# A change to a kernel

A Trainium2 kernel in Tile. Each change is traced through the code before it is run; then its result is given, and at the end why.

## The inputs

From the reference program:

~~~python
D_MODEL = 1024
BATCH = 1
SEQ = 512
DEPTH = 2
CONV_CH = 512
N_HEADS = 8
HEAD_DIM = 64
ATTN_CH = N_HEADS * HEAD_DIM
D_MIX = CONV_CH + ATTN_CH
D_IN = 2 * CONV_CH + 3 * ATTN_CH
CONV_K = 31
GRID_W = 64
WIN_R = 8
WIN_C = 16
Q_CB = 16
N_CB = GRID_W // Q_CB
BAND_C = Q_CB + WIN_C
D_FF = 2816
N_EXPERTS = 8
TOP_K = 2
D_FF_EXPERT = 3584
MOE_BLK = 128
N_DENSE = (DEPTH + 1) // 2
N_MOE = DEPTH // 2
D_PLE = 256
LN_EPS = 1e-5
DEEPNORM_ALPHA = (2.0 * DEPTH) ** 0.25
DEEPNORM_BETA = (8.0 * DEPTH) ** -0.25
kernel_name = "hybrid_conformer_natten_moe_deepnorm_encoder"
_drawn_inputs = setup_inputs
def setup_inputs(seed: int = 0) -> dict:
    key = jax.random.key(seed)
    ks = jax.random.split(key, 32)
    f32 = jnp.float32
    nrm = lambda k, shape, s: jax.random.normal(k, shape, f32) * s
    gain = lambda k, shape: 1.0 + 0.02 * jax.random.normal(k, shape, f32)
    return {
        "x": jax.random.normal(ks[0], (BATCH, SEQ, D_MODEL), f32),
        "p": jax.random.normal(ks[1], (DEPTH, BATCH, SEQ, D_PLE), f32),
        "ln_in_g": gain(ks[2], (D_MODEL,)),
        "ln_in_b": nrm(ks[3], (D_MODEL,), 0.02),
        "w_in": nrm(ks[4], (DEPTH, D_MODEL, D_IN), D_MODEL ** -0.5),
        "b_in": nrm(ks[5], (DEPTH, D_IN), 0.02),
        "conv_w": nrm(ks[6], (DEPTH, CONV_K, CONV_CH), CONV_K ** -0.5),
        "conv_b": nrm(ks[7], (DEPTH, CONV_CH), 0.02),
        "conv_ln_g": gain(ks[8], (DEPTH, CONV_CH)),
        "conv_ln_b": nrm(ks[9], (DEPTH, CONV_CH), 0.02),
        "rpb": nrm(ks[10], (DEPTH, N_HEADS, 2 * WIN_R - 1, 2 * WIN_C - 1), 0.02),
        "w_out": nrm(ks[11], (DEPTH, D_MIX, D_MODEL), D_MIX ** -0.5 * DEEPNORM_BETA),
        "b_out": nrm(ks[12], (DEPTH, D_MODEL), 0.02),
        "ln1_g": gain(ks[13], (DEPTH, D_MODEL)),
        "ln1_b": nrm(ks[14], (DEPTH, D_MODEL), 0.02),
        "ffn_w1": nrm(ks[15], (N_DENSE, D_MODEL, D_FF), D_MODEL ** -0.5),
        "ffn_w3": nrm(ks[16], (N_DENSE, D_MODEL, D_FF), D_MODEL ** -0.5),
        "ffn_w2": nrm(ks[17], (N_DENSE, D_FF, D_MODEL), D_FF ** -0.5 * DEEPNORM_BETA),
        "w_router": nrm(ks[18], (N_MOE, D_MODEL, N_EXPERTS), D_MODEL ** -0.5),
        "moe_w1": nrm(ks[19], (N_MOE, N_EXPERTS, D_MODEL, D_FF_EXPERT), D_MODEL ** -0.5),
        "moe_w3": nrm(ks[20], (N_MOE, N_EXPERTS, D_MODEL, D_FF_EXPERT), D_MODEL ** -0.5),
        "moe_w2": nrm(ks[21], (N_MOE, N_EXPERTS, D_FF_EXPERT, D_MODEL), D_FF_EXPERT ** -0.5 * DEEPNORM_BETA),
        "ple_w": nrm(ks[22], (DEPTH, D_PLE, D_MODEL), D_PLE ** -0.5 * DEEPNORM_BETA),
        "ple_gate_w": nrm(ks[23], (DEPTH, D_MODEL, D_MODEL), D_MODEL ** -0.5),
        "ple_gate_b": nrm(ks[24], (DEPTH, D_MODEL), 0.02),
        "ln2_g": gain(ks[25], (DEPTH, D_MODEL)),
        "ln2_b": nrm(ks[26], (DEPTH, D_MODEL), 0.02),
    }
def setup_inputs(seed=0):
    import zlib
    import numpy as np
    out = dict(_drawn_inputs(seed))
    spreads = {}
    factors = {'b_in': 6.306,
     'conv_b': 4.451,
     'conv_ln_g': 4.884,
     'conv_ln_b': 6.48,
     'rpb': 52.245,
     'ple_gate_b': 24.908,
     'b_out': 3.021}
    for name, (base, spread) in spreads.items():
        noise = np.random.default_rng([zlib.crc32(name.encode()), seed]).standard_normal(out[name].shape)
        drawn = base * np.exp(spread * noise) if base else spread * noise
        out[name] = __import__('jax').numpy.asarray(drawn.astype(out[name].dtype))
    for name, factor in factors.items():
        out[name] = (out[name] * factor).astype(out[name].dtype)
    return out
~~~

## The kernel

This version passes the check below. Parts that the changes do not touch are left out, as marked.

~~~python
from contextlib import ExitStack
import numpy as np
import concourse.bass as bass
import concourse.tile as tile
from concourse import mybir
from concourse._compat import with_exitstack
from concourse.masks import make_identity
F32 = mybir.dt.float32
F32R = mybir.dt.float32r
F16 = mybir.dt.float16
I32 = mybir.dt.int32
U32 = mybir.dt.uint32
AF = mybir.ActivationFunctionType
OP = mybir.AluOpType
AX = mybir.AxisListType
PSUM = bass.MemoryType.PSUM
DRAM = bass.MemoryType.DRAM
P = 128
T = 512
TB = T // P
D = 1024
KD = D // P
DEPTH = 2
CH = 512
CB = CH // P
NH = 8
KW = 31
GW = 64
ROWS = T // GW
QC = 16
BAND = 32
NCB = GW // QC
BAND0 = [min(max(j * QC - 8, 0), GW - BAND) for j in range(NCB)]
DFF = 2816
FB = DFF // P
DPLE = 256
NE = 8
FE = 3584
EPS = 1e-5
ALPHA = (2.0 * DEPTH) ** 0.25
NEG = -1.0e30
C_BIN, C_CW, C_CB, C_CG, C_CLB, C_L1G, C_L1B, C_L2G, C_L2B, C_N = 0, 20, 144, 148, 152, 156, 164, 172, 180, 188
RANKS = (0, 1, 2, 3, 7, 6, 5, 4)
LEVELS = (tuple(range(128, 513, 32)), (128, 160, 192, 256, 320, 384, 448, 512), (64, 128, 160, 192, 256, 352), (64, 128, 160, 192, 256),
          (64, 96, 128), (64, 96, 128, 160), (64, 96, 128, 160, 192), (64, 96, 128, 160, 192, 256))
NL = max(len(l) for l in LEVELS)
NB = max(len(l) for l in LEVELS[4:])
def _possible(p, a, b):
    low = LEVELS[p][a - 1] + 1 if a else 0
    low = max(low, LEVELS[4 + p][b - 1] + 1 if b else 0)
    if p == 0:
        low = max(low, 2 * T // NE)
    need = LEVELS[4 + p][b - 1] + 1 if b else 0
    return low <= LEVELS[p][a] and (p + 1) * low + (NE - 2 * p - 1) * need <= 2 * T and (p > 0 or low + (NE - 1) * LEVELS[p][a] >= 2 * T)
@with_exitstack
def encoder_kernel(ctx: ExitStack, tc: tile.TileContext, A: dict, out: bass.AP, dbg=None):
    nc = tc.nc
    dbg = dbg or {}
    stop = dbg.get("stop", "")
    const = ctx.enter_context(tc.tile_pool(name="const", bufs=1))
    small = ctx.enter_context(tc.tile_pool(name="small", bufs=4))
    res = ctx.enter_context(tc.tile_pool(name="res", bufs=1))
    wraw = ctx.enter_context(tc.tile_pool(name="wraw", bufs=3))
    mpool = ctx.enter_context(tc.tile_pool(name="mpool", bufs=2))
    psum = ctx.enter_context(tc.tile_pool(name="psum", bufs=6, space=PSUM))
    dram = ctx.enter_context(tc.tile_pool(name="dram", bufs=1, space=DRAM))
    def mm_tile(shape=None):
        return psum.tile(shape or [P, 512], F32, tag="mm", name="mm", bufs=6)
    def tp_tile(shape=None):
        return psum.tile(shape or [P, 4, P], F32, tag="tp", name="tp", bufs=2)
    R = [res.tile([P, D], F32, name=f"R{t}") for t in range(TB)]
    cols = const.tile([P, DEPTH * C_N + 16], F32, name="cols")
    nc.scalar.dma_start(cols, A["cols"])
    def load_x(tb):
        nc.sync.dma_start(R[tb], A["x"][0, tb * P:(tb + 1) * P, :])
    load_x(0)
    ident = const.tile([P, P], F32, name="ident")
    make_identity(nc, ident)
    onesm = const.tile([P, P], F32, name="onesm")
    nc.vector.memset(onesm, 1.0 / CH)
    neghalf = const.tile([P, 4], F32, name="neghalf")
    nc.gpsimd.memset(neghalf, -0.5)
    def col(i, base, k=0):
        c = i * C_N + base + k
        return cols[:, c:c + 1]
    def bcast_row(dst, row):
        n = row.shape[-1]
        nc.sync.dma_start(dst, bass.AP(tensor=row.tensor, offset=row.offset, ap=[[0, P], [1, n]]))
    def split(hi, lo, src, eng=None):
        nc.scalar.activation(hi, src, AF.Copy)
        (eng or nc.vector).tensor_tensor(lo, src, hi.bitcast(F32), op=OP.subtract)
    def mm3(o, lh, ll, rh, rl, start, stop):
        nc.tensor.matmul(o, lhsT=lh, rhs=rh, start=start, stop=False)
        nc.tensor.matmul(o, lhsT=lh, rhs=rl, start=False, stop=False)
        nc.tensor.matmul(o, lhsT=ll, rhs=rh, start=False, stop=stop)
    dense = ExitStack()
    whl = dense.enter_context(tc.tile_pool(name="whl", bufs=3))
    tpool = dense.enter_context(tc.tile_pool(name="tpool", bufs=2))
    def hunit():
        return tpool.tile([P, 2, 4, T], F32R, tag="T", name="T")
    def unit():
        return mpool.tile([P, 2, 4, T], F32R, tag="M", name="M")
    def kslice(w, r0, nk, c0, n):
        return w[r0:r0 + nk * P, c0:c0 + n].rearrange("(k p) c -> p k c", p=P)
    class Stream:
        def __init__(self):
            self.specs, self.ready = [], []
        def add(self, a, b, *pieces):
            self.specs.append((a, b, pieces))
        def issue(self, eng=None, hi_eng=None):
            if not self.specs:
                return
            hi, lo = whl.tile([P, 2048], F32R, tag="hi", name="hi"), whl.tile([P, 2048], F32R, tag="lo", name="lo")
            w, low = self.load(self.specs.pop(0), hi, lo, hi_eng)
            self.ready.append(w)
            if eng is False:
                return low
            low(eng)
        def load(self, spec, hi, lo, hi_eng=None):
            a, b, pieces = spec
            raw = wraw.tile([P, 2048], F32, tag="raw", name="raw")[:, :a * b].rearrange("p (a b) -> p a b", b=b)
# ... lines 122 to 127 left out
            else:
                hi_eng.tensor_copy(hi, raw)
            def low(eng=None, part=slice(None)):
                (eng or nc.vector).tensor_tensor(lo[:, part], raw[:, part], hi[:, part].bitcast(F32), op=OP.subtract)
            return (hi, lo), low
        def next(self):
            return self.ready.pop(0)
    st = Stream()
    FG = ((0, 8), (8, 8), (16, 6))
# ... lines 137 to 156 left out
    class LayerNorm:
        def __init__(self, work, gcol, bcol, hT, bufs=3, full=2):
            self.work, self.gcol, self.bcol, self.hT, self.xn, self.st, self.bufs, self.full = work, gcol, bcol, hT, {}, {}, bufs, full
        def stats(self, tb):
            x = R[tb]
            s6 = small.tile([P, 2, 6], F32, name="s6")
            for h in range(2):
                nc.vector.bn_stats(s6[:, h], x[:, h * 512:(h + 1) * 512])
            mv = small.tile([P, 2], F32, name="mv")
            nc.vector.bn_aggr(mv, s6)
            ve = small.tile([P, 1], F32, name="ve")
            nc.vector.tensor_scalar(ve, mv[:, 1:2], EPS, None, op0=OP.add)
            rs = small.tile([P, 1], F32, name="rs")
            nc.gpsimd.tensor_tensor(rs, ve, neghalf[:, :1], op=OP.pow)
            nm = small.tile([P, 1], F32, name="nmr")
            nc.gpsimd.tensor_scalar(nm, mv[:, 0:1], -1.0, rs, op0=OP.mult, op1=OP.mult)
            self.st[tb] = rs, nm
        def apply(self, tb):
            rs, nm = self.st.pop(tb)
            xn = self.work.tile([P, D], F32, name="xn", tag="w4k", bufs=self.bufs)
            nc.scalar.activation(xn, R[tb], AF.Identity, scale=rs, bias=nm)
            self.xn[tb] = xn
        def rows(self, g, b, extra=None):
            self.rg = self.work.tile([P, D], F32, name="rg", tag="rg", bufs=1)
            self.rb = self.work.tile([P, D], F32, name="rb", tag="rb", bufs=1)
            bcast_row(self.rg, g)
            bcast_row(self.rb, b)
            if extra is not None:
                bo = self.work.tile([P, D], F32, name="bo", tag="bo", bufs=1)
                bcast_row(bo, extra)
                nc.gpsimd.tensor_scalar(self.rg, self.rg, ALPHA, 0.0, op0=OP.mult, op1=OP.add)
                nc.gpsimd.tensor_scalar(self.rb, self.rb, ALPHA, 0.0, op0=OP.mult, op1=OP.add)
                nc.gpsimd.tensor_tensor(self.rb, self.rb, bo, op=OP.add)
        def update(self, tb):
            nc.gpsimd.tensor_tensor(R[tb], self.xn[tb], self.rg, op=OP.mult)
            nc.gpsimd.tensor_tensor(R[tb], R[tb], self.rb, op=OP.add)
        def turn(self, tb, nxt=None):
# ... lines 194 to 201 left out
            for h in range(2):
                full = self.work.tile([P, 4, P], F32, name="full", tag="w2k", bufs=self.full)
# ... lines 204 to 212 left out
    def tok_block(ps, tb, un, k0, nk, w, start, stop):
        uh, ul = un[:, 0], un[:, 1]
        ts = slice(tb * P, (tb + 1) * P)
        for k in range(nk):
            mm3(ps, uh[:, k0 + k, ts], ul[:, k0 + k, ts], w[0][:, k], w[1][:, k], start and k == 0, stop and k == nk - 1)
    def pair_chunks():
        a, b = st.next(), st.next()
        return a, b
    def half_blocks(hT, done, before={}, eng=None):
        pss = [mm_tile() for _ in range(TB)]
        for h in range(2):
# ... lines 224 to 233 left out
    def value_blocks(hT, w, within, after):
        pss = []
        for tb in range(TB):
            ps = mm_tile()
            for h in range(2):
                tok_block(ps, tb, hT[h], 0, 4, w[h], h == 0, h == 1)
                (after if h else within).get(tb, lambda: None)()
            pss.append(ps)
        return pss
    def proj_phase(i, hT, vps):
        with ExitStack() as es:
            ap = es.enter_context(tc.tile_pool(name=f"attn{i}", bufs=1))
            vd = dram.tile([T, CH], F32, name=f"vd{i}")
            vb = ap.tile([P, CH], F32, name="vb", tag="u", bufs=3)
            bcast_row(vb, A["b_in"][i, 2048:2560])
            for tb in range(TB):
                vt = ap.tile([P, CH], F32, name="vt", tag="w2k", bufs=4)
                nc.vector.tensor_tensor(vt, vps[tb], vb, op=OP.add)
                nc.sync.dma_start(vd[tb * P:(tb + 1) * P, :], vt)
            hbias = ap.tile([P, 8], F32, name="hbias")
            nc.vector.tensor_scalar(hbias, cols[:, i * C_N:i * C_N + 8], 0.5, None, op0=OP.mult)
            acc = [ap.tile([P, T], F32, name=f"acc{c}") for c in range(CB)]
            acc2 = ap.tile([P, T], F32, name="part3")
# ... lines 257 to 261 left out
            def load_v(hp):
                v = ap.tile([P, NCB, 2, P], F32, name="v", bufs=2)
                for j in range(NCB):
                    for ih in range(2):
                        src = vd[:, :].rearrange("(r c) n -> r c n", c=GW)[ih * 4:ih * 4 + 4, BAND0[j]:BAND0[j] + BAND, hp * P:(hp + 1) * P]
                        nc.sync.dma_start(v[:, j, ih], src)
                vb_hp[hp] = v
            class Tile:
                pass
            def load_bias(t):
                t.E = ap.tile([P, 2, 256], F32, name="E", bufs=2)
                nc.sync.dma_start(t.E, A["bias"][i, t.hp, t.j])
            def stage_a(t):
# ... lines 275 to 277 left out
                t.S = ap.tile([P, 2, 256], F32, name="S", bufs=3)
                mx = small.tile([P, 2], F32, name="mx")
                sm = small.tile([P, 2], F32, name="sm")
# ... lines 281 to 287 left out
                nm = small.tile([P, 2], F32, name="nm")
# ... lines 289 to 292 left out
            def stage_b(t):
                pt = tp_tile()
                for s in range(2):
                    for ih in range(2):
                        nc.tensor.transpose(pt[:, 2 * s + ih], t.S[:, s, ih * P:(ih + 1) * P], ident)
                t.pT = ap.tile([P, 4, P], F32, name="pT", bufs=2)
                nc.scalar.activation(t.pT, pt, AF.Copy)
                t.rc = small.tile([P, 2], F32, name="rc")
                nc.vector.reciprocal(t.rc, t.sm)
            def stage_c(t):
                po = mm_tile([P, 2, 64])
                for s in range(2):
                    for ih in range(2):
                        nc.tensor.matmul(po[:, s], lhsT=t.pT[:, 2 * s + ih], rhs=vb_hp[t.hp][:, t.j, ih, s * 64:(s + 1) * 64],
                                         start=ih == 0, stop=ih == 1)
                t.o = ap.tile([P, 2, 64], F32, name="o", bufs=2)
                nc.vector.tensor_tensor(t.o, po, t.rc[:, :, None].to_broadcast([P, 2, 64]), op=OP.mult)
            def stage_d(t):
                pt = tp_tile([P, P])
                nc.tensor.transpose(pt, t.o.rearrange("p a b -> p (a b)"), ident)
                pv = pt.rearrange("p (r c) -> p r c", c=QC)
                mh = ma_h[:, t.hp].rearrange("p (r c) -> p r c", c=GW)[:, :, t.j * QC:(t.j + 1) * QC]
                ml = ma_l[:, t.hp].rearrange("p (r c) -> p r c", c=GW)[:, :, t.j * QC:(t.j + 1) * QC]
                nc.scalar.activation(mh, pv, AF.Copy)
                nc.vector.tensor_tensor(ml, pv, mh.bitcast(F32), op=OP.subtract)
            def slot(main=None, light=False):
                for t in list(pipe):
                    t.age += 1
# ... lines 321 to 335 left out
                if ready:
# ... lines 337 to 340 left out
                    if ready:
                        load_bias(ready[0])
            def hblock(w, c0, evac):
                o = mm_tile()
                def half(h):
                    def f():
                        th, tl = hT[h][:, 0], hT[h][:, 1]
                        for q in range(4):
                            k = 4 * h + q
                            mm3(o, w[0][:, k, c0:c0 + P], w[1][:, k, c0:c0 + P], th[:, q], tl[:, q], k == 0, k == KD - 1)
                        if h:
                            evac(o)
                    return f
                for h in range(2):
                    slot(half(h), light=c0 == 0)
            def glu(cb):
                w = st.next()
                st.issue(nc.gpsimd)
                at = ap.tile([P, T], F32, name="at", tag="w2k", bufs=4)
                tg = ap.tile([P, T], F32, name="tg", tag="w2k", bufs=4)
                u = ap.tile([P, T + 30], F32, name="u", tag="u", bufs=3)
# ... lines 362 to 369 left out
                def tap_v(t):
                    nc.vector.scalar_tensor_tensor(out=y, in0=u[:, t:t + T], scalar=cw(t), in1=y, op0=OP.mult, op1=OP.add)
                def tap_p(t, y):
                    tm = ap.tile([P, T], F32, name="tm", tag="w2k", bufs=4)
                    nc.scalar.activation(tm, u[:, t:t + T], AF.Copy, scale=cw(t))
                    nc.gpsimd.tensor_tensor(y, y, tm, op=OP.add)
# ... lines 376 to 382 left out
            def qkproj(hp):
# ... lines 384 to 386 left out
                q = ap.tile([P, T], F32, name="q", bufs=1)
                k = ap.tile([P, T], F32, name="k", bufs=1)
# ... lines 389 to 404 left out
            def part(ch, tbs, hps):
                def f():
                    for tb in tbs:
                        if pso[ch][tb] is None:
                            pso[ch][tb] = mm_tile()
                        ts = slice(tb * P, (tb + 1) * P)
                        for hp in hps:
                            mm3(pso[ch][tb], ma_h[:, hp, ts], ma_l[:, hp, ts], wo[ch][0][:, hp], wo[ch][1][:, hp], hp == 0, False)
                return f
# ... lines 414 to 427 left out
            for cb in range(CB):
                nc.vector.tensor_tensor(acc[cb], acc[cb], pm, op=OP.subtract)
                sq = ap.tile([P, T], F32, name="sq", tag="w2k", bufs=4)
# ... lines 431 to 438 left out
            ve = small.tile([P, 4], F32, name="ve4")
            nc.vector.tensor_scalar(ve, pvr, EPS, None, op0=OP.add)
            rs = small.tile([P, 4], F32, name="rs4")
# ... lines 442 to 462 left out
            def attn_block(tb):
                part(1, (tb,), range(4))()
            def conv_block(tb):
                tok_block(pso[1][tb], tb, mixc, 0, 4, wc, False, True)
                add_res(1, tb, pso[1][tb])
        return attn_block, conv_block
    def add_res(ch, tb, ps):
        x = R[tb][:, ch * 512:(ch + 1) * 512]
        nc.vector.tensor_tensor(x, x, ps, op=OP.add)
    class Ple:
        def __init__(self, work, i, hT, bufs):
            self.work, self.i, self.hT = work, i, hT
            pr = work.tile([P, TB, DPLE], F32, name="pr", tag="w4k", bufs=bufs)
            nc.sync.dma_start(pr, A["p"][i, 0].rearrange("(t p) c -> p t c", p=P))
            self.u = work.tile([P, 2, 4, T], F32R, name="U", tag="U", bufs=1)
            self.pT, self.wp = self.u[:, :, 0:2], self.u[:, :, 2:4]
            for k in range(2):
                pt = tp_tile()
                for tb in range(TB):
                    nc.tensor.transpose(pt[:, tb], pr[:, tb, k * P:(k + 1) * P], ident)
                v = pt.rearrange("p a b -> p (a b)")
                nc.scalar.activation(self.pT[:, 0, k], v, AF.Copy)
                nc.vector.tensor_tensor(self.pT[:, 1, k], v, self.pT[:, 0, k].bitcast(F32), op=OP.subtract)
            self.gb = work.tile([P, D], F32, name="gb", tag="bo", bufs=1)
            bcast_row(self.gb, A["ple_gate_b"][i])
        def half(self, ch):
            raw = wraw.tile([P, 2048], F32, tag="raw", name="raw")[:, :1024].rearrange("p (a b) -> p a b", b=512)
            nc.sync.dma_start(raw, kslice(A["ple_w"][self.i], 0, 2, ch * 512, 512))
            split(self.wp[:, 0], self.wp[:, 1], raw)
        def emb(self, tb):
            ts = slice(tb * P, (tb + 1) * P)
            pp = mm_tile()
            for k in range(2):
                mm3(pp, self.pT[:, 0, k, ts], self.pT[:, 1, k, ts], self.wp[:, 0, k], self.wp[:, 1, k], k == 0, k == 1)
            self.pp[tb] = pp
        def done(self, ch):
            cs = slice(ch * 512, (ch + 1) * 512)
            self.pp = {}
            def f(tb, ps):
                if tb not in self.pp:
                    self.emb(tb)
                z = self.work.tile([P, 512], F32, name="z", tag="w2k", bufs=2)
                nc.vector.tensor_tensor(z, ps, self.gb[:, cs], op=OP.add)
                nc.scalar.activation(z, z, AF.Sigmoid)
                nc.vector.tensor_tensor(z, z, self.pp[tb], op=OP.mult)
                nc.vector.scalar_tensor_tensor(out=R[tb][:, cs], in0=R[tb][:, cs], scalar=ALPHA, in1=z, op0=OP.mult, op1=OP.add)
            return f
    def ffn(work, hT):
        for g, (f0, nf) in enumerate(FG):
            gs = [unit() for _ in range((nf + 3) // 4)]
            for f in range(f0, f0 + nf):
# ... lines 514 to 525 left out
                s1 = work.tile([P, T], F32, name="s1", tag="w2k", bufs=2)
# ... lines 527 to 530 left out
            for ch in range(2):
                if f0 == 16 and ch == 1:
                    break
                if f0 == 16:
                    u = work.tile([P, 2, 4, T], F32R, name="U", tag="U", bufs=1)
# ... lines 536 to 548 left out
        def block(tb):
            ps = mm_tile()
            tok_block(ps, tb, gs[0], 0, 4, w[0], True, False)
            tok_block(ps, tb, gs[1], 0, 2, w[1], False, True)
            add_res(1, tb, ps)
        return block, first
    def dump():
        for tb in range(TB):
            nc.sync.dma_start(out[tb * P:(tb + 1) * P, :], R[tb])
    slot = const.tile([P, TB, NE], F32, name="slot")
    gates = const.tile([P, TB, NE, 2], F16, name="gates")
    dest = const.tile([P, TB, 2], I32, name="dest")
    arm = const.tile([P, NE], I32, name="arm")
    first = const.tile([P, NE], I32, name="first")
    order = const.tile([P, NE], I32, name="order")
    ydram = dram.tile([4 * T, D], F32, name="ydram")
    WS, XS, GS = 1024.0, 16.0, 1024.0
    class Route:
        def __init__(self, rt):
            self.rt = rt
            self.iota8 = self.tile("iota8", NE)
            nc.gpsimd.iota(self.iota8, pattern=[[1, NE]], base=0, channel_multiplier=0, allow_small_or_imprecise_dtypes=True)
            self.before, self.ones = self.tile("before", P), self.tile("ones", P)
            nc.gpsimd.memset(self.before, 1.0)
            nc.gpsimd.affine_select(out=self.before, in_=self.before, pattern=[[1, P]], compare_op=OP.is_gt, fill=0.0, base=0, channel_multiplier=-1)
            nc.gpsimd.memset(self.ones, 1.0)
            self.wr = self.tile("wr", KD, NE)
            nc.sync.dma_start(self.wr.rearrange("p k e -> p (k e)"), A["router"])
            self.levels = self.tile("levels", 2 * NE * NL + NE)
            nc.sync.dma_start(self.levels, A["levels"])
        def tile(self, name, *shape):
            return self.rt.tile([P, *shape], F32, name=name)
        def choice(self, hT):
# ... lines 582 to 588 left out
            ls, v8, f8 = self.tile("ls", TB, NE), self.tile("v8", TB, 8), self.tile("f8", TB, 8)
            i8 = self.rt.tile([P, TB, 8], U32, name="i8")
# ... lines 591 to 595 left out
            self.oh = oh = self.tile("oh", TB, 2, NE)
            wide = [P, TB, 2, NE]
            nc.vector.tensor_tensor(oh, self.iota8[:, None, None, :].to_broadcast(wide), f8[:, :, :2, None].to_broadcast(wide), op=OP.is_equal)
            self.sel = self.tile("sel", TB, NE)
            nc.vector.tensor_tensor(self.sel, oh[:, :, 0], oh[:, :, 1], op=OP.add)
            ed, es = self.tile("ed", TB, 2), self.tile("es", TB, 1)
# ... lines 602 to 604 left out
        def places(self):
# ... lines 606 to 611 left out
            pos = self.tile("pos", TB + 1, NE)
            nc.vector.tensor_copy(pos, pp)
            cnt, pos = pos[:, TB], pos[:, :TB]
            key, oh8, rank = self.tile("key", NE), self.tile("oh8", NE, NE), self.tile("rank", NE)
# ... lines 616 to 620 left out
            pm = self.tile("pm", TB, NE, NE)
            def permute(dst, src, back=False):
                nc.vector.tensor_tensor(pm[:, 0], oh8.rearrange("p r e -> p e r") if back else oh8, across(src), op=OP.mult)
                nc.vector.tensor_reduce(dst, pm[:, 0], axis=AX.X, op=OP.add)
            def permute4(dst, src):
                wide = [P, TB, NE, NE]
                nc.vector.tensor_tensor(pm, oh8[:, None].to_broadcast(wide), src[:, :, None, :].to_broadcast(wide), op=OP.mult)
                nc.vector.tensor_reduce(dst, pm, axis=AX.X, op=OP.add)
            cr, orf = self.tile("cr", NE), self.tile("orf", NE)
# ... lines 630 to 632 left out
            gt, af, pad = self.tile("gt", NE, NL), self.tile("af", NE), self.tile("pad", NE)
            th, wd = (self.levels[:, q * NE * NL:(q + 1) * NE * NL].rearrange("p (e l) -> p e l", l=NL) for q in range(2))
            nc.vector.tensor_tensor(gt, cr[:, :, None].to_broadcast([P, NE, NL]), th, op=OP.is_gt)
            nc.vector.tensor_reduce(af, gt, axis=AX.X, op=OP.add)
            nc.vector.scalar_tensor_tensor(out=af[:, :4], in0=af[:, :4], scalar=float(NB), in1=af[:, 4:], op0=OP.mult, op1=OP.add)
            nc.vector.tensor_scalar(af[:, :4], af[:, :4], -float(NB + 1), None, op0=OP.add)
            nc.vector.tensor_copy(arm, af)
            sl = self.tile("sl", TB, NE)
            nc.vector.scalar_tensor_tensor(out=sl, in0=pos, scalar=1.0, in1=self.sel, op0=OP.add, op1=OP.mult)
            permute4(slot, sl)
            nc.vector.tensor_scalar(slot, slot, -1.0, None, op0=OP.add)
            er, g2 = self.tile("er", TB, 1), self.tile("g2", TB, 2, NE)
            nc.vector.tensor_reduce(self.es[:, :, 0], self.ed, axis=AX.X, op=OP.add)
            nc.vector.reciprocal(er, self.es)
            nc.vector.scalar_tensor_tensor(out=self.ed, in0=self.ed, scalar=GS, in1=er.to_broadcast([P, TB, 2]), op0=OP.mult, op1=OP.mult)
            nc.vector.tensor_tensor(g2, self.oh, self.ed[:, :, :, None].to_broadcast([P, TB, 2, NE]), op=OP.mult)
            nc.vector.tensor_tensor(sl, g2[:, :, 0], g2[:, :, 1], op=OP.add)
            gp = self.tile("gp", TB, NE)
# ... lines 651 to 655 left out
            start, base, df = self.tile("start", NE), self.tile("base", NE), self.tile("df", TB, 2)
# ... lines 657 to 665 left out
    def state16(un, tb):
        h16 = un.rearrange("p a b c -> p (a b c)").bitcast(F16).rearrange("p (s t d) -> p s t d", s=2, t=TB)
        hi, lo = h16[:, 0, tb], h16[:, 1, tb]
        nc.scalar.activation(hi, R[tb], AF.Copy, scale=XS)
        nc.vector.scalar_tensor_tensor(out=lo, in0=R[tb], scalar=XS, in1=hi, op0=OP.mult, op1=OP.subtract)
        return h16
    def moe(mo, h16):
        nf = FE // P
        iota = mo.tile([P, T], F16, name="iota")
        nc.gpsimd.iota(iota, pattern=[[1, T]], base=0, channel_multiplier=0, allow_small_or_imprecise_dtypes=True)
        more = unit().rearrange("p a b c -> p a (b c)").bitcast(F32)
        SP, POOL = mybir.EngineType.SP, mybir.EngineType.Pool
        class Expert:
            def __init__(self, r, n):
                self.r, self.n = r, n
            def specs(self):
                e = bass.ds(exps[self.r], 1)
                for f in range(nf):
                    yield KD, A["w13"][e, f]
                for d in range(4):
                    for q in range(4):
                        yield 7, A["w2"][e, 4 * d + q]
            def slots(self, S):
                n, self.S = self.n, S
                for tb in range(TB):
                    nc.vector.tensor_scalar(self.S[:, tb], iota[:, :n], slot[:, tb, self.r:self.r + 1], None, op0=OP.is_equal)
            def gather(self, X):
                n, S, self.X = self.n, self.S, X
                g = min(KD, 1 << ((512 // n).bit_length() - 1))
                for s in range(2):
                    for k0 in range(0, KD, g):
                        px = mm_tile([P, g, n])
                        for k in range(g):
                            for tb in range(TB):
                                nc.tensor.matmul(px[:, k], lhsT=h16[:, s, tb, (k0 + k) * P:(k0 + k + 1) * P], rhs=S[:, tb],
                                                 start=tb == 0, stop=tb == TB - 1)
                        if s == 0:
                            nc.scalar.activation(X[:, s, k0:k0 + g], px, AF.Copy)
                        else:
                            nc.vector.tensor_copy(X[:, s, k0:k0 + g], px)
            def weights(self):
                n = self.n
                self.gc = mo.tile([P, 4], F32, name="gc", bufs=4)
                pg = tp_tile([P, 4, 2])
                cuts = [(b, min(P, n - b)) for b in range(0, n, P)]
                for b, m in cuts:
                    for tb in range(TB):
                        nc.tensor.matmul(pg[:m, b // P], lhsT=self.S[:, tb, b:b + m], rhs=gates[:, tb, self.r], start=tb == 0, stop=tb == TB - 1)
                for b, m in cuts:
                    nc.vector.tensor_reduce(self.gc[:m, b // P:b // P + 1], pg[:m, b // P], axis=AX.X, op=OP.add)
            def mmf(self, o, w, k, c, x, start, stop):
                cs = slice(c * P, (c + 1) * P)
                nc.tensor.matmul(o, lhsT=w[0][:, k, cs], rhs=x[0], start=start, stop=False)
                nc.tensor.matmul(o, lhsT=w[0][:, k, cs], rhs=x[1], start=False, stop=False)
                nc.tensor.matmul(o, lhsT=w[1][:, k, cs], rhs=x[0], start=False, stop=stop)
            def step(self, j, w):
                n, X, G = self.n, self.X, self.G
                if j < nf:
                    ps = [mm_tile([P, n]) for _ in range(2)]
                    for c in range(2):
                        for k in range(KD):
                            self.mmf(ps[c], w, k, c, (X[:, 0, k], X[:, 1, k]), k == 0, k == KD - 1)
                    sil = mo.tile([P, T], F32, name="sil", bufs=2)[:, :n]
                    def gated():
                        nc.scalar.activation(sil, ps[0], AF.Silu, scale=1.0 / (WS * XS))
                        nc.vector.scalar_tensor_tensor(out=sil, in0=ps[1], scalar=1.0 / WS, in1=sil, op0=OP.mult, op1=OP.mult)
                    def after():
                        nc.scalar.activation(G[:, 0, j], sil, AF.Copy)
                        nc.gpsimd.tensor_tensor(G[:, 1, j], sil, G[:, 0, j], op=OP.subtract)
                    return [gated, after]
                d, q = divmod(j - nf, 4)
                if q == 0:
                    self.ps = [mm_tile([P, n]) for _ in range(2)]
                ps = self.ps
                for c in range(2):
                    for k in range(7):
                        f = 7 * q + k
                        self.mmf(ps[c], w, k, c, (G[:, 0, f], G[:, 1, f]), f == 0, f == nf - 1)
                if q < 3:
                    return []
                yT = []
                def after():
                    for c in range(2):
                        y = mo.tile([P, T], F32, name="yT", bufs=4)[:, :n]
                        nc.scalar.activation(y, ps[c], AF.Copy, scale=1.0 / (WS * XS * GS))
                        yT.append(y)
                def rows(b):
                    m = min(P, n - b)
                    pt = tp_tile([P, 256])
                    for c in range(2):
                        nc.tensor.transpose(pt[:m, c * P:(c + 1) * P], yT[c][:, b:b + m], ident)
                    Y = mo.tile([P, 256], F32, name="Y", bufs=4)
                    nc.vector.tensor_scalar(Y[:m], pt[:m], self.gc[:m, b // P:b // P + 1], None, op0=OP.mult)
                    eng, row = (nc.sync, rows_sp) if self.r % 4 == 3 and d == 3 else (nc.gpsimd, rowv)
                    eng.dma_start(ydram[bass.ds(row[self.r] + b, m), d * 256:(d + 1) * 256], Y[:m])
                return [after] + [lambda b=b: rows(b) for b in range(0, n, P)]
        def group(*xs):
            if not xs:
                return
            nt = sum(x.n for x in xs)
            todo, js = [], [list(x.specs()) for x in xs]
            for j in range(len(js[0])):
                for x, sp in zip(xs, js):
                    todo.append((x, j) + sp[j])
            ready, count = [], [0]
            def issue():
                if not todo:
                    return
                x, j, a, src = todo.pop(0)
                m = count[0] % 5
                count[0] += 1
                raw = (wraw.tile([P, 2048], F32, tag="raw", name="raw") if m < 3 else more[:, m - 3])[:, :a * 256]
                nc.sync.dma_start(raw, src.rearrange("e p n -> p (e n)"))
                hi = mo.tile([P, 2048], F16, name="whi", bufs=3)[:, :a * 256]
                lo = mo.tile([P, 2048], F16, name="wlo", bufs=3)[:, :a * 256]
                nc.scalar.activation(hi, raw, AF.Copy, scale=WS)
                nc.vector.scalar_tensor_tensor(out=lo, in0=raw, scalar=WS, in1=hi, op0=OP.mult, op1=OP.subtract)
                ready.append((x, j, [v.rearrange("p (a b) -> p a b", b=256) for v in (hi, lo)]))
            S = mo.tile([P, TB, nt], F16, name="S")
            b = 0
            for x in xs:
                x.slots(S[:, :, b:b + x.n])
                b += x.n
            issue()
            X = mo.tile([P, 2, KD, nt], F16, name="X")
            G = mo.tile([P, 2, nf, nt], F16, name="G")
            b = 0
            for x in xs:
                x.G = G[:, :, :, b:b + x.n]
                x.gather(X[:, :, :, b:b + x.n])
                b += x.n
            issue()
            for x in xs:
                x.weights()
            late = []
            while ready:
                issue()
                x, j, w = ready.pop(0)
                now = x.step(j, w)
                if late:
                    late.pop(0)()
                if now:
                    now.pop(0)()
                late += now
            for f in late:
                f()
        exps = [nc.values_load(order[0:1, r:r + 1], engines=[SP], min_val=0, max_val=NE - 1) for r in range(NE)]
        rowv = [nc.values_load(first[0:1, r:r + 1], engines=[POOL], min_val=0, max_val=3 * T) for r in range(NE)]
        rows_sp = {r: nc.values_load(first[0:1, r:r + 1], engines=[SP], min_val=0, max_val=3 * T) for r in (3, 7)}
        for p in range(4):
            v = nc.values_load(arm[0:1, p:p + 1], min_val=0, max_val=len(LEVELS[p]) * NB - 1)
            for i, _ in enumerate(tc.Switch(v, len(LEVELS[p]) * NB)):
                a, b = divmod(i, NB)
                if b < len(LEVELS[4 + p]) and _possible(p, a, b) and ("only" not in dbg or (p, a, b) in dbg["only"]):
                    group(Expert(p, LEVELS[p][a]), Expert(4 + p, LEVELS[4 + p][b]))
    def finish(work):
        gb = wraw.tile([P, 2048], F32, tag="raw", name="raw")
        gr, br = gb[:, :D], gb[:, D:]
        bcast_row(gr, A["ln2_g"][1])
        bcast_row(br, A["ln2_b"][1])
        for t2 in range(0, TB, 2):
            for s in range(2):
                for tb in (t2, t2 + 1):
                    nc.gpsimd.indirect_dma_start(out=R[tb], out_offset=None, in_=ydram[:, :],
                                                 in_offset=bass.IndirectOffsetOnAxis(ap=dest[:, tb, s:s + 1], axis=0), compute_op=OP.add)
        ln = LayerNorm(work, None, None, None, bufs=4)
        for tb in range(TB + 1):
            if tb < TB:
                ln.stats(tb)
                ln.apply(tb)
                if tb == 2:
                    nc.gpsimd.tensor_tensor(ln.xn[1], ln.xn[1], gr, op=OP.mult)
            if tb:
                x = ln.xn[tb - 1]
                if tb != 2:
                    nc.vector.tensor_tensor(x, x, gr, op=OP.mult)
                nc.vector.tensor_tensor(x, x, br, op=OP.add)
                nc.sync.dma_start(out[(tb - 1) * P:tb * P, :], x)
    dense.enter_context(tc.manual_schedule())
    hT = [hunit(), hunit()]
    with tc.tile_pool(name="ln0", bufs=1) as work:
# ... lines 847 to 850 left out
        low = st.issue(False, hi_eng=nc.vector)
# ... lines 852 to 859 left out
        def third():
            ln.stats(3)
            ln.turn(2, 3)
            ln.rows(A["ln_in_g"], A["ln_in_b"], A["b_out"][0])
        def rest():
            st.issue()
            for tb in range(TB):
                ln.update(tb)
        def second():
            ln.turn(1)
            ln.stats(2)
            ln.apply(2)
        vps = value_blocks(hT, pair_chunks(), {0: second, 1: third, 2: lambda: ln.turn(3)}, {2: rest, 3: st.issue})
    for i in range(DEPTH):
        moe_layer = i % 2 == 1
        attn_block, conv_block = proj_phase(i, hT, vps)
        with tc.tile_pool(name=f"mid{i}", bufs=1) as work:
# ... lines 877 to 902 left out
            def third():
                ln.turn(TB - 1)
                ple.emb(1)
            def placed(tb, ps):
                if moe_layer:
                    h16[0] = state16(h16[1], tb)
                done(tb, ps)
                if moe_layer and tb == 0:
                    rt.choice(hT)
                if moe_layer and tb == 2:
                    rt.places()
# ... lines 914 to 917 left out
            if i == 0:
                zero = work.tile([P, D], F32, name="xn", tag="w4k", bufs=4)
# ... lines 920 to 934 left out
                def rest():
                    ln.turn(TB - 1)
                    for tb in range(TB):
                        ln.update(tb)
                    st.issue()
# ... lines 940 to 948 left out
    with tc.manual_schedule():
        with tc.tile_pool(name="moe", bufs=1) as mo:
            moe(mo, h16[0])
        with tc.tile_pool(name="fin", bufs=1) as work:
            finish(work)
def _cols(x, n):
    return np.ascontiguousarray(x.reshape(n, P).T)
def _host(inputs):
# ... lines 957 to 969 left out
    a = {"cols": np.ascontiguousarray(np.concatenate(parts, axis=1)),
         "levels": np.tile(np.concatenate([levels.ravel(), np.array(RANKS, np.float32)]), (P, 1))}
# ... lines 972 to 998 left out
_RAW = ["x", "p", "ln_in_g", "ln_in_b", "w_in", "b_in", "w_out", "b_out", "ln1_g", "ln1_b", "ffn_w1", "ffn_w3", "ffn_w2",
        "ple_w", "ple_gate_w", "ple_gate_b", "ln2_g", "ln2_b"]
def kernel(**inputs):
# ... lines 1002 to 1006 left out
    aps = {n: nc.dram_tensor(f"in_{n}_dram", a.shape, mybir.dt.from_np(a.dtype), kind="ExternalInput").ap()
           for n, a in host.items()}
    o = nc.dram_tensor("out_0_dram", (1, T, D), F32, kind="ExternalOutput").ap()
# ... lines 1010 to 1014 left out
~~~

## The check

Each version is built for the chip and then run in the instruction-level simulator with its race detector on. The run must end, and the outputs must be finite and agree with the reference within bounds. A version can fail by a data race, a semaphore race, a deadlock, NaN or inf, wrong values, a read of memory that it has not written, or a refusal by the build. The simulator fills memory that was never written with NaN and refuses most reads of bytes that still belong to an earlier tile. Tile gives a tile its slot at its first write; tiles of one tag take their slots in the order in which the code first writes them, while other ready work may be reordered; a deadlock over slots is found when the kernel is built.

## Change 1, to the kernel above

~~~diff
--- before.py
+++ after.py
@@ -40,18 +40,23 @@
 ALPHA = (2.0 * DEPTH) ** 0.25
 NEG = -1.0e30
 C_BIN, C_CW, C_CB, C_CG, C_CLB, C_L1G, C_L1B, C_L2G, C_L2B, C_N = 0, 20, 144, 148, 152, 156, 164, 172, 180, 188
-RANKS = (0, 1, 2, 3, 7, 6, 5, 4)
-LEVELS = (tuple(range(128, 513, 32)), (128, 160, 192, 256, 320, 384, 448, 512), (64, 128, 160, 192, 256, 352), (64, 128, 160, 192, 256),
-          (64, 96, 128), (64, 96, 128, 160), (64, 96, 128, 160, 192), (64, 96, 128, 160, 192, 256))
+RANKS = (0, 1, 2, 7, 6, 5, 4, 3)
+LEVELS = ((128, 160, 192, 224, 256, 288, 320, 352, 384, 416, 448, 480, 512), (128, 160, 176, 192, 224, 256, 320, 384, 448, 512),
+          (64, 96, 128, 144, 160, 176, 192, 256, 352), (64, 96, 128), (64, 96, 128, 160), (64, 108, 136, 176), (64, 96, 128, 160, 208), (64, 96, 128, 160, 192, 256))
+NCH = 44
+UNITS = ((0, 3, 0, 15), (0, 4, 15, 28), (0, 5, 28, 44), (1, 6, 0, 44), (2, 7, 0, 44))
 NL = max(len(l) for l in LEVELS)
-NB = max(len(l) for l in LEVELS[4:])
-def _possible(p, a, b):
-    low = LEVELS[p][a - 1] + 1 if a else 0
-    low = max(low, LEVELS[4 + p][b - 1] + 1 if b else 0)
-    if p == 0:
-        low = max(low, 2 * T // NE)
-    need = LEVELS[4 + p][b - 1] + 1 if b else 0
-    return low <= LEVELS[p][a] and (p + 1) * low + (NE - 2 * p - 1) * need <= 2 * T and (p > 0 or low + (NE - 1) * LEVELS[p][a] >= 2 * T)
+NB = max(len(l) for l in LEVELS[3:])
+def _possible(u, a, b):
+    i, j = UNITS[u][:2]
+    la, lb = LEVELS[i], LEVELS[j]
+    i, j = RANKS[i], RANKS[j]
+    low_j = lb[b - 1] + 1 if b else 0
+    low_i = max(low_j, la[a - 1] + 1 if a else 0)
+    most = i * T + (j - i) * la[a] + (NE - j) * min(la[a], lb[b])
+    return low_i <= la[a] and (i + 1) * low_i + (j - i) * low_j <= 2 * T <= most
+NT = max(LEVELS[u[0]][a] + LEVELS[u[1]][b] for n, u in enumerate(UNITS) for a in range(len(LEVELS[u[0]])) for b in range(len(LEVELS[u[1]]))
+         if _possible(n, a, b))
 @with_exitstack
 def encoder_kernel(ctx: ExitStack, tc: tile.TileContext, A: dict, out: bass.AP, dbg=None):
     nc = tc.nc
@@ -634,8 +639,10 @@
             th, wd = (self.levels[:, q * NE * NL:(q + 1) * NE * NL].rearrange("p (e l) -> p e l", l=NL) for q in range(2))
             nc.vector.tensor_tensor(gt, cr[:, :, None].to_broadcast([P, NE, NL]), th, op=OP.is_gt)
             nc.vector.tensor_reduce(af, gt, axis=AX.X, op=OP.add)
-            nc.vector.scalar_tensor_tensor(out=af[:, :4], in0=af[:, :4], scalar=float(NB), in1=af[:, 4:], op0=OP.mult, op1=OP.add)
-            nc.vector.tensor_scalar(af[:, :4], af[:, :4], -float(NB + 1), None, op0=OP.add)
+            for u0, nu, i, ni in ((3, 3, 0, 1), (6, 2, 1, 2)):
+                nc.vector.scalar_tensor_tensor(out=af[:, u0:u0 + nu], in0=af[:, i:i + ni].to_broadcast([P, nu]), scalar=float(NB), in1=af[:, u0:u0 + nu],
+                                               op0=OP.mult, op1=OP.add)
+            nc.vector.tensor_scalar(af[:, 3:], af[:, 3:], -float(NB + 1), None, op0=OP.add)
             nc.vector.tensor_copy(arm, af)
             sl = self.tile("sl", TB, NE)
             nc.vector.scalar_tensor_tensor(out=sl, in0=pos, scalar=1.0, in1=self.sel, op0=OP.add, op1=OP.mult)
@@ -676,21 +683,17 @@
         more = unit().rearrange("p a b c -> p a (b c)").bitcast(F32)
         SP, POOL = mybir.EngineType.SP, mybir.EngineType.Pool
         class Expert:
-            def __init__(self, r, n):
+            def __init__(self, r, n, b, S):
                 self.r, self.n = r, n
+                self.S = S[:, :, :n]
+                self.X = X_all[:, 2 * KD * b:2 * KD * (b + n)].rearrange("p (s k n) -> p s k n", s=2, n=n)
+                self.G = G_all[:, 2 * nf * b:2 * nf * (b + n)].rearrange("p (s k n) -> p s k n", s=2, n=n)
+                self.gc = gcs[:, r]
             def specs(self):
                 e = bass.ds(exps[self.r], 1)
-                for f in range(nf):
-                    yield KD, A["w13"][e, f]
-                for d in range(4):
-                    for q in range(4):
-                        yield 7, A["w2"][e, 4 * d + q]
-            def slots(self, S):
-                n, self.S = self.n, S
-                for tb in range(TB):
-                    nc.vector.tensor_scalar(self.S[:, tb], iota[:, :n], slot[:, tb, self.r:self.r + 1], None, op0=OP.is_equal)
-            def gather(self, X):
-                n, S, self.X = self.n, self.S, X
+                return [(KD, A["w13"][e, f]) for f in range(nf)] + [(7, A["w2"][e, c]) for c in range(NCH - nf)]
+            def gather(self):
+                n, S, X = self.n, self.S, self.X
                 g = min(KD, 1 << ((512 // n).bit_length() - 1))
                 for s in range(2):
                     for k0 in range(0, KD, g):
@@ -705,7 +708,6 @@
                             nc.vector.tensor_copy(X[:, s, k0:k0 + g], px)
             def weights(self):
                 n = self.n
-                self.gc = mo.tile([P, 4], F32, name="gc", bufs=4)
                 pg = tp_tile([P, 4, 2])
                 cuts = [(b, min(P, n - b)) for b in range(0, n, P)]
                 for b, m in cuts:
@@ -746,7 +748,7 @@
                 yT = []
                 def after():
                     for c in range(2):
-                        y = mo.tile([P, T], F32, name="yT", bufs=4)[:, :n]
+                        y = mo.tile([P, 256 if self.r > 2 else T], F32, name="yT", tag="yT2" if self.r > 2 else "yT", bufs=2)[:, :n]
                         nc.scalar.activation(y, ps[c], AF.Copy, scale=1.0 / (WS * XS * GS))
                         yT.append(y)
                 def rows(b):
@@ -754,26 +756,33 @@
                     pt = tp_tile([P, 256])
                     for c in range(2):
                         nc.tensor.transpose(pt[:m, c * P:(c + 1) * P], yT[c][:, b:b + m], ident)
-                    Y = mo.tile([P, 256], F32, name="Y", bufs=4)
+                    Y = mo.tile([P, 256], F32, name="Y", bufs=3)
                     nc.vector.tensor_scalar(Y[:m], pt[:m], self.gc[:m, b // P:b // P + 1], None, op0=OP.mult)
-                    eng, row = (nc.sync, rows_sp) if self.r % 4 == 3 and d == 3 else (nc.gpsimd, rowv)
+                    eng, row = (nc.sync, rows_sp) if self.r in rows_sp and d == 3 else (nc.gpsimd, rowv)
                     eng.dma_start(ydram[bass.ds(row[self.r] + b, m), d * 256:(d + 1) * 256], Y[:m])
                 return [after] + [lambda b=b: rows(b) for b in range(0, n, P)]
-        def group(*xs):
-            if not xs:
-                return
-            nt = sum(x.n for x in xs)
-            todo, js = [], [list(x.specs()) for x in xs]
-            for j in range(len(js[0])):
-                for x, sp in zip(xs, js):
-                    todo.append((x, j) + sp[j])
+        def unit_of(xi, xj, c0, c1):
+            mine, other = range(c0, c1), list(range(NCH))
+            todo = []
+            for m, c in enumerate(mine):
+                if c1 - c0 == NCH:
+                    n = 1
+                else:
+                    n = NCH * m // (c1 - c0 - 1) - (NCH * (m - 1) // (c1 - c0 - 1) if m else 0)
+                    todo += [(xj, other.pop(0)) for _ in range(n)]
+                todo.append((xi, c))
+                if c1 - c0 == NCH:
+                    todo.append((xj, other.pop(0)))
+            specs = {x: x.specs() for x in (xi, xj)}
+            todo = [(x, c) + specs[x][c] for x, c in todo]
+            new = [xj] if c0 else [xi, xj]
             ready, count = [], [0]
             def issue():
                 if not todo:
                     return
                 x, j, a, src = todo.pop(0)
-                m = count[0] % 5
-                count[0] += 1
+                m = turn[0] % 5
+                turn[0] += 1
                 raw = (wraw.tile([P, 2048], F32, tag="raw", name="raw") if m < 3 else more[:, m - 3])[:, :a * 256]
                 nc.sync.dma_start(raw, src.rearrange("e p n -> p (e n)"))
                 hi = mo.tile([P, 2048], F16, name="whi", bufs=3)[:, :a * 256]
@@ -781,27 +790,20 @@
                 nc.scalar.activation(hi, raw, AF.Copy, scale=WS)
                 nc.vector.scalar_tensor_tensor(out=lo, in0=raw, scalar=WS, in1=hi, op0=OP.mult, op1=OP.subtract)
                 ready.append((x, j, [v.rearrange("p (a b) -> p a b", b=256) for v in (hi, lo)]))
-            S = mo.tile([P, TB, nt], F16, name="S")
-            b = 0
-            for x in xs:
-                x.slots(S[:, :, b:b + x.n])
-                b += x.n
             issue()
-            X = mo.tile([P, 2, KD, nt], F16, name="X")
-            G = mo.tile([P, 2, nf, nt], F16, name="G")
-            b = 0
-            for x in xs:
-                x.G = G[:, :, :, b:b + x.n]
-                x.gather(X[:, :, :, b:b + x.n])
-                b += x.n
+            if len(new) == 2:
+                xi.gather()
             issue()
-            for x in xs:
-                x.weights()
             late = []
             while ready:
                 issue()
                 x, j, w = ready.pop(0)
+                if x is xj and j == 0:
+                    x.gather()
                 now = x.step(j, w)
+                if x in new:
+                    x.weights()
+                    new.remove(x)
                 if late:
                     late.pop(0)()
                 if now:
@@ -809,15 +811,26 @@
                 late += now
             for f in late:
                 f()
+        turn = [0]
         exps = [nc.values_load(order[0:1, r:r + 1], engines=[SP], min_val=0, max_val=NE - 1) for r in range(NE)]
         rowv = [nc.values_load(first[0:1, r:r + 1], engines=[POOL], min_val=0, max_val=3 * T) for r in range(NE)]
-        rows_sp = {r: nc.values_load(first[0:1, r:r + 1], engines=[SP], min_val=0, max_val=3 * T) for r in (3, 7)}
-        for p in range(4):
-            v = nc.values_load(arm[0:1, p:p + 1], min_val=0, max_val=len(LEVELS[p]) * NB - 1)
-            for i, _ in enumerate(tc.Switch(v, len(LEVELS[p]) * NB)):
-                a, b = divmod(i, NB)
-                if b < len(LEVELS[4 + p]) and _possible(p, a, b) and ("only" not in dbg or (p, a, b) in dbg["only"]):
-                    group(Expert(p, LEVELS[p][a]), Expert(4 + p, LEVELS[4 + p][b]))
+        rows_sp = {r: nc.values_load(first[0:1, r:r + 1], engines=[SP], min_val=0, max_val=3 * T) for r in UNITS[-1][:2]}
+        X_all = mo.tile([P, 2 * KD * NT], F16, name="X")
+        G_all = mo.tile([P, 2 * nf * NT], F16, name="G")
+        gcs = mo.tile([P, NE, 4], F32, name="gcs")
+        for u, (i, j, c0, c1) in enumerate(UNITS):
+            li, lj = LEVELS[i], LEVELS[j]
+            S = mo.tile([P, TB, max(LEVELS[q][-1] + LEVELS[r][-1] for q, r, *_ in UNITS)], F16, name="S", bufs=1)
+            for r, b, n in ((i, 0, li[-1]), (j, li[-1], lj[-1]))[1 if c0 else 0:]:
+                for tb in range(TB):
+                    nc.vector.tensor_scalar(S[:, tb, b:b + n], iota[:, :n], slot[:, tb, r:r + 1], None, op0=OP.is_equal)
+            v = nc.values_load(arm[0:1, 3 + u:4 + u], min_val=0, max_val=len(li) * NB - 1)
+            start = turn[0]
+            for k, _ in enumerate(tc.Switch(v, len(li) * NB)):
+                a, b = divmod(k, NB)
+                if b < len(lj) and _possible(u, a, b) and ("only" not in dbg or (u, a, b) in dbg["only"]):
+                    turn[0] = start
+                    unit_of(Expert(i, li[a], 0, S), Expert(j, lj[b], li[a], S[:, :, li[-1]:]), c0, c1)
     def finish(work):
         gb = wraw.tile([P, 2048], F32, tag="raw", name="raw")
         gr, br = gb[:, :D], gb[:, D:]
~~~

### Trace

1. Hunks in order.
 - Constants: `RANKS` and `LEVELS` change, `UNITS` splits position 0's 44 chunks over three units, `_possible` is rewritten, and `NT` is new.
 - `places`: arm indices now go to `af[:, 3:]`.
 - `Expert`: S, X, G and gc become views of `S`, `X_all`, `G_all`, `gcs`.
 - `rows`/`after`: tags `yT` and `yT2` have 2 slots each, and `Y` has 3.
 - `unit_of`: a new interleave, with xj's gather and both weights moved into the loop. `sil` (bufs=2), `whi`/`wlo` (3) and `late` are unchanged.
 - Driver: S per unit, and one Switch per unit on `arm[3+u]`.

2. Arm arithmetic. NB is the maximum of 3, 4, 4, 5, 6, so 6. For position 3, `af[3] = af[0]*6 + af[3] - 7`. With counts a+1 and b+1 this gives 6a+b. Positions 4 and 5 also use `af[:, 0:1]`, while 6 and 7 use 1 and 2. These match the first two fields of `UNITS`, and column 0 is not overwritten before it is read. The host lines that fill the threshold table are left out.

3. Could `_possible` drop a real arm? The top i+1 ranks each hold at least `low_i`, and the next j-i hold at least `low_j`. The upper bound is T for the first i ranks, la[a] for the next j-i, and the smaller level for the rest. Both bounds are sound. Top levels 128, 160, 176, 208, 256, 352 cover 1024/8, /7, /6, /5, /4, /3 = 128, 146, 170, 204, 256, 341. Nothing real is dropped.

4. Space. The largest pairs are 608 (512+96), 608, 620 (512+108, since 481+5*65=806), 576 and 608 (352+256, since 771+193=964). So NT=620. G_all is 2*28*620*2=69440 bytes, X_all 19840, S 4*720*2=5760. The old maximum pair was 608: 68096, 19456, 4864. Growth is 2624 bytes. `yT` falls from 8192 to 4096+2048 and `Y` from 4096 to 3072, which saves 3072. The total shrinks by about 448 bytes, so room is not the problem.

5. PSUM shapes. n=108 gives g=4, 432 fp32. n=144, 176 and 208 give g=2, at most 416. n=64 gives g=8, exactly 512. Each is at most the 512 fp32 of a bank, which is what the Trainium skill's PSUM page allows per matmul output.

6. State carried across units. Position 0 uses offset 0 and the same level `a` in units 0, 1, 2, because the same count selects it. `G[:, :, 0..14]` is written in unit 0 and 15..27 in unit 1, and `for f in late: f()` flushes each unit. Unit 2 starts at chunk 28, q=0, so `self.ps` exists on that new object. `gcs[:, 0]` is written by `x.weights()` in unit 0 only, before the reads in unit 2. In units 1 and 2 S lacks xi's columns, but xi does not gather there. No unwritten read appears.

7. Interleave for unit 2. c1-c0-1=15, so the cumulative xj chunks are 44*m//15 = 0, 2, 5, 8, 11, 14 and so on, up to 44 at m=15. The order is xi28; xj0,1,xi29; xj2,3,4,xi30; xj5,6,7,xi31; xj8,9,10,xi32. All 44 and 16 chunks are consumed.

8. Backlog of `late`. Each step pops one entry before `now.pop(0)()`, then appends the rest. An up-projection step (j<28) appends one `after`; a down step with q<3 appends none; q=3 appends ceil(n/128) rows.
 - First trips: xi28 leaves 0, xj0 leaves 1, xj1 leaves 1, xi29 leaves 0.
 - Before xi31 (q=3) the length is 1. One is popped and, with n=512, four rows are appended, so the queue is [r0,r1,r2,r3].

9. Does the two-slot `yT` survive? The rows of xi31 leave within four steps, and xi's next `after` is at xi35, 16 steps later. For xj, chunks 31, 35, 39, 43 create `yT2`; the queue after xi39 is one xj row plus four xi rows, and it empties by xj35 since chunks 32 to 34, xi40 and xj35's own pop remove five. In units 3 and 4 the queue is at most 5 and the next pair is 8 steps away. Both tags hold.

10. Does the two-slot `sil` survive the same backlog? `gated` makes the first write, `nc.scalar.activation(sil, ps[0], ...)`, and the last readers are in `after`, deferred through `late`. From [r0,r1,r2,r3]:
 - xj8: pops r0, writes sil A, queue [r1,r2,r3,after8].
 - xj9: pops r1, writes sil B, queue [r2,r3,after8,after9].
 - xj10: pops r2, then writes sil C.
 At C, `after8` and `after9` are not yet issued, and both still read A and B. The tag has two slots. C waits for A's release, which needs `nc.scalar.activation(G[:, 0, j], sil, AF.Copy)` of xj8, issued two steps later in the code (xi32 pops r3, xj11 pops after8).

11. Did the earlier code meet this? It put both experts' 28 up steps before any rows, so the queue was one long and each step popped the preceding `after` before its own `gated`. The unit split is what places rows of one expert in front of up steps of the other.

12. Could reordering rescue it? The reader of A is otherwise ready, so a free scheduler might lift it. The call is under `with tc.manual_schedule():`, whose name and hand-built order point to code order. Then C and the copy of A are both on ScalarE, whose queue is strict FIFO according to the Trainium skill's TensorE page, with C first: a cycle. How the builder treats this mode is not printed, so some doubt stays.

13. Which arms are affected? With three rows (n from 288), [r0,r1,r2] gives xj8 → [r1,r2,after8], xj9 → [r2,after8,after9]; xj10 pops r2 and again needs a third sil. With two rows xj10 pops after8 first and is safe. `_possible` admits (512,108), and every admitted arm is built, so the data does not have to select it. Units 0 and 1 have no xi rows, and xj's one or two rows stay within two slots.

14. Remaining places. `turn[0] = start` restarts each arm equally, and every arm of a unit consumes the same number of chunks. `rows_sp` covers positions 2 and 7, which are the ones tested by `self.r in rows_sp`. PSUM `mm` must hold two banks for xi's open sums and two for xj's pair, which its six cover.

15. Weighing: arithmetic, shapes, space and carried state hold. The one fault met is the third `sil` write before the first tile's readers are issued, in unit 2 with at least three row blocks. It should surface as a slot deadlock at build, if the manual schedule keeps code order.

Verdict before the run: it deadlocks (chance of passing: 30 in 100).

### Result

The version deadlocked.

~~~text
DeadlockException: Deadlock detected!
Tile sil_310073 (needed by I-310080, InstActivation from kernel.py::732) is waiting for a slot of tag 'sil' (without tag= or offset=, a tile's tag is its name) of pool 'moe' (bufs=2); all of that tag's slots are held by sil_309943, sil_310008.
If the tiles on a line above must be live at the same time, raise bufs= for their tag or give some of them another tag.
  line 1023, in kernel: with tile.TileContext(nc) as tc:
~~~

## Why change 1 failed

Another version passed the same check. Against the failing version:

~~~diff
--- before.py
+++ after.py
@@ -794,7 +794,7 @@
             if len(new) == 2:
                 xi.gather()
             issue()
-            late = []
+            late = [[], []]
             while ready:
                 issue()
                 x, j, w = ready.pop(0)
@@ -804,12 +804,13 @@
                 if x in new:
                     x.weights()
                     new.remove(x)
-                if late:
-                    late.pop(0)()
+                for q in late:
+                    if q:
+                        q.pop(0)()
                 if now:
                     now.pop(0)()
-                late += now
-            for f in late:
+                late[j >= nf] += now
+            for f in late[0] + late[1]:
                 f()
         turn = [0]
         exps = [nc.values_load(order[0:1, r:r + 1], engines=[SP], min_val=0, max_val=NE - 1) for r in range(NE)]
~~~

The message names tag `sil` of pool `moe` with bufs=2: a third `sil`, first written by an InstActivation (`nc.scalar.activation(sil, ps[0], AF.Silu, ...)`, the only activation that writes `sil`), while two earlier ones hold both slots. Their last readers are in `after`, which waits in the single FIFO `late`. `UNITS` entry (0, 5, 28, 44) puts the down steps of position 0 among the up steps of position 5.

With n=512, xi31 leaves [r0,r1,r2,r3]. Then xj8 pops r0 and writes sil A, xj9 pops r1 and writes sil B, and xj10 pops r2 and writes sil C. `after8` comes only with xj11, behind C on the in-order ScalarE stream, so C waits for ever. The message names no unit or arm. By the code only this unit can do it, in any arm whose position 0 has three or more row blocks: units 0 and 1 put at most two rows before an up step, and units 3 and 4 run all up steps before any rows.

The passing kernel ran both experts' up steps before any rows, so each step popped the previous `after` before its own `gated`.

The repair keeps two queues, `late[j >= nf] += now`, and pops one entry of each per step. Rows can no longer stand in front of an `after`, and the previous `after` is popped before `gated` runs, so no older `sil` then waits for its readers to be issued: a cure. The deciding rule, a slot returns only after its tile's last reader, comes from the message and the code.

On a chip. The build stops while the instructions are being ordered, so no program exists and nothing reaches a chip.

The trace in hindsight. The forecast was right. Step 10 decided it, with the interleave and backlog counts of steps 7 and 8; recounted, they hold: cumulative chunks 0, 2, 5, 8, 11, four rows after xi31, sil C at xj10. The result settles the doubt of step 12: under `manual_schedule()` the reader was not lifted ahead of the waiting write. That step rested on a guess about the builder. Which arm was met first stays open.

To carry over. When work deferred through one FIFO is re-interleaved so that long batches of one kind precede another kind, count how many tiles of each tag await their deferred last reader at the next first write, and compare that with `bufs`.
